# A change to a kernel

A Trainium2 kernel in Tile for eight cores. Each change is traced through the code before it is run; then its result is given, and at the end why.

## The inputs

From the reference program:

~~~python
D_MODEL = 1024
BATCH = 1
SEQ = 512
DEPTH = 1
HGRN_HEADS = 8
HGRN_DK = 128
HGRN_DV = 128
HGRN_WIDTH = HGRN_HEADS * HGRN_DK
HGRN_CHUNK = 64
CONV_CH = D_MODEL // 2
CONV_WIDTH = 31
N_EXPERTS = 16
N_GROUPS = 4
EXPERTS_PER_GROUP = N_EXPERTS // N_GROUPS
TOP_K = 2
EXPERT_FF = 512
IN_COLS = 4 * HGRN_WIDTH + 2 * CONV_CH + 2 * D_MODEL
EPS = 1e-6
kernel_name = "hgrn2_conformer_gated_moe_adaln"
_drawn_inputs = setup_float32
def setup_float32(seed: int = 0) -> dict:
    key = jax.random.key(0)
    ks = jax.random.split(key, 24)
    f32 = jnp.float32
    def nrm(k, shape, scale):
        return jax.random.normal(k, shape, f32) * scale
    H_DV = HGRN_HEADS * HGRN_DV
    return {
        "x": nrm(ks[0], (BATCH, SEQ, D_MODEL), 1.0),
        "c": nrm(ks[1], (BATCH, D_MODEL), 1.0),
        "w_ada": nrm(ks[2], (DEPTH, D_MODEL, 6 * D_MODEL), 0.5 * D_MODEL ** -0.5),
        "b_ada": nrm(ks[3], (DEPTH, 6 * D_MODEL), 0.02),
        "norm_mix_g": 1.0 + nrm(ks[4], (DEPTH, D_MODEL), 0.02),
        "w_in": nrm(ks[5], (DEPTH, D_MODEL, IN_COLS), D_MODEL ** -0.5),
        "hgrn_lb_logits": nrm(ks[6], (DEPTH, HGRN_WIDTH), 0.5),
        "hgrn_onorm_g": 1.0 + nrm(ks[7], (DEPTH, HGRN_HEADS, HGRN_DV), 0.02),
        "w_o_hgrn": nrm(ks[8], (DEPTH, H_DV, D_MODEL), H_DV ** -0.5),
        "conv_w": nrm(ks[9], (DEPTH, CONV_WIDTH, CONV_CH), CONV_WIDTH ** -0.5),
        "conv_b": nrm(ks[10], (DEPTH, CONV_CH), 0.02),
        "conv_ln_g": 1.0 + nrm(ks[11], (DEPTH, CONV_CH), 0.02),
        "conv_ln_b": nrm(ks[12], (DEPTH, CONV_CH), 0.02),
        "w_o_conv": nrm(ks[13], (DEPTH, CONV_CH, D_MODEL), CONV_CH ** -0.5),
        "w_out": nrm(ks[14], (DEPTH, D_MODEL, D_MODEL), D_MODEL ** -0.5),
        "norm_ffn_g": 1.0 + nrm(ks[15], (DEPTH, D_MODEL), 0.02),
        "w_router": nrm(ks[16], (D_MODEL, N_EXPERTS), D_MODEL ** -0.5),
        "router_bias": nrm(ks[17], (N_EXPERTS,), 0.01),
        "w_gate_e": nrm(ks[18], (DEPTH, N_EXPERTS, D_MODEL, EXPERT_FF), D_MODEL ** -0.5),
        "w_up_e": nrm(ks[19], (DEPTH, N_EXPERTS, D_MODEL, EXPERT_FF), D_MODEL ** -0.5),
        "w_down_e": nrm(ks[20], (DEPTH, N_EXPERTS, EXPERT_FF, D_MODEL), EXPERT_FF ** -0.5),
        "final_norm_g": 1.0 + nrm(ks[21], (D_MODEL,), 0.02),
    }
def setup_float32(seed=0):
    import zlib
    import numpy as np
    out = dict(_drawn_inputs(seed))
    spreads = {}
    factors = {'norm_mix_g': 4.899,
     'hgrn_onorm_g': 22.958,
     'conv_b': 34.136,
     'conv_ln_g': 51.424,
     'conv_ln_b': 64.0,
     'final_norm_g': 7.608,
     'norm_ffn_g': 8.0,
     'router_bias': 8.0}
    for name, (base, spread) in spreads.items():
        noise = np.random.default_rng([zlib.crc32(name.encode()), seed]).standard_normal(out[name].shape)
        drawn = base * np.exp(spread * noise) if base else spread * noise
        out[name] = __import__('jax').numpy.asarray(drawn.astype(out[name].dtype))
    for name, factor in factors.items():
        out[name] = (out[name] * factor).astype(out[name].dtype)
    return out
def setup_inputs():
    return {k: jnp.asarray(v).astype(jnp.bfloat16) for k, v in setup_float32(0).items()}
~~~

## The kernel

This version passes the check below.

~~~python
import numpy as np
from concourse import mybir
import concourse.bass as bass
BF = mybir.dt.bfloat16
F16 = mybir.dt.float16
F32 = mybir.dt.float32
FR = mybir.dt.float32r
AF = mybir.ActivationFunctionType
OP = mybir.AluOpType
AX = mybir.AxisListType
GROUPS = [list(range(8))]
EPS = 1e-6
def input_shard_spec():
    return {}
def _consts():
    u = np.arange(128)[:, None]
    t = np.arange(128)[None, :]
    mats = [(u == t)]
    for h in (2, 4, 8, 16, 32, 64):
        r = (t // (2 * h)) * 2 * h + h - 1
        mats.append(((t > r) & (u > r) & (u <= t)) | ((t <= r) & (u > t) & (u <= r)))
    mats.append(u <= t)
    mats.append(u > t)
    mats.append(np.ones((128, 128), bool))
    masks = [(u == t)]
    for h in (1, 2, 4, 8, 16, 32, 64):
        m = (u // (2 * h) == t // (2 * h)) & (u % (2 * h) < h) & (t % (2 * h) >= h)
        masks.append(m[:, (np.arange(128) % (2 * h)) >= h])
    id2 = (u % 64) == np.arange(64)[None, :]
    mats = np.concatenate(mats, 1)
    masks = np.concatenate(masks, 1)
    return mats.astype(np.float16), masks.astype(np.float16), id2.astype(np.float16)
def kernel(tc, ins, outs):
    ET = mybir.EngineType
    sb_cm = tc.sbuf_pool(name="sb", bufs=1)
    wk2_cm = tc.sbuf_pool(name="wk2", bufs=2)
    ps_cm = tc.psum_pool(name="ps", bufs=1)
    with sb_cm as sb, wk2_cm as wk2, ps_cm as ps:
        with tc.manual_schedule(engines={ET.PE, ET.Activation, ET.DVE, ET.SP, ET.Pool}):
            _body(tc, ins, outs, sb, wk2, ps)
def _body(tc, ins, outs, sb, wk2, ps):
    nc = tc.nc
    ET = mybir.EngineType
    V, A, G, PE, SP = nc.vector, nc.scalar, nc.gpsimd, nc.tensor, nc.sync
    out = outs[0]
    mats_np, masks_np, id2_np = _consts()
    mats_d = nc.inline_tensor(mats_np, name="c_mats")
    masks_d = nc.inline_tensor(masks_np, name="c_masks")
    id2_d = nc.inline_tensor(id2_np, name="c_id2")
    hg_cm = tc.sbuf_pool(name="hg", bufs=1)
    hg = hg_cm.__enter__()
    NB = {"F": 3, "D": 2, "S": 2, "O": 1}
    def bank(tag, dtype=F32, shape=(128, 512)):
        return ps.tile(list(shape), dtype, name="bank" + tag, tag="bank" + tag, bufs=NB[tag])
    bulk = []
    def ld(o, i, paced=True, depth=2):
        ins_ = SP.dma_start(out=o, in_=i)
        if paced:
            if len(bulk) >= depth:
                tc.add_manual_dep(ins_.ins, bulk[-depth].ins.name,
                                  mybir.DependencyInfo(mybir.DependencyClass.Sync, mybir.DependencyReason.DATA),
                                  reason="pace")
            bulk.append(ins_)
        return ins_
    win, w_ada, x = ins["w_in"], ins["w_ada"], ins["x"]
    xt = sb.tile([128, 4, 1024], BF, name="xt")
    for j in range(2):
        A.dma_start(out=xt[:, j], in_=x[0, j * 128 : (j + 1) * 128, :])
    crow = sb.tile([16, 128], BF, name="crow")
    SP.dma_start(out=crow[0:8, :], in_=ins["c"][0].rearrange("(k f) -> k f", f=128))
    SP.dma_start(out=crow[8:16, :], in_=ins["norm_mix_g"][0].rearrange("(k f) -> k f", f=128))
    pid = SP.partition_id()
    bada1 = sb.tile([1, 256], BF, name="bada1")
    SP.dma_start(out=bada1[:], in_=ins["b_ada"][0:1, bass.ds(pid * 256, 256)])
    wada1 = sb.tile([128, 8, 256], BF, name="wada1")
    SP.dma_start(out=wada1[:], in_=w_ada[0, :, bass.ds(pid * 256, 256)].rearrange("(k p) c -> p k c", p=128))
    W = sb.tile([128, 8, 7, 128], BF, name="W")
    def ldw(slot, col, n=128, off=0, **kw):
        return ld(W[:, :, slot, off : off + n],
           win[0, :, bass.ds(pid * n + col, n)].rearrange("(k p) c -> p k c", p=128), **kw)
    for j in range(2, 4):
        SP.dma_start(out=xt[:, j], in_=x[0, j * 128 : (j + 1) * 128, :])
    rows = sb.tile([32, 128], BF, name="rows")
    rowon = sb.tile([1, 128], BF, name="rowon")
    rows2 = sb.tile([33, 128], BF, name="rows2")
    G.memset(rows2[:], 0.0)
    rows3 = sb.tile([16, 64], BF, name="rows3")
    mats = sb.tile([128, 10, 128], F16, name="mats")
    masks = hg.tile([128, 576], F16, name="masks")
    id2 = sb.tile([128, 64], F16, name="id2")
    ldw(0, 1024, paced=False)
    def after(ins_, other):
        tc.add_manual_dep(ins_.ins, other.ins.name,
                          mybir.DependencyInfo(mybir.DependencyClass.Sync, mybir.DependencyReason.DATA),
                          reason="pace")
    def loads1(other):
        after(ldw(1, 2048, paced=False), other)
        for dup in range(2):
            SP.dma_start(out=rows2[1 - dup : 32 - dup, dup * 64 : dup * 64 + 64], in_=ins["conv_w"][0, :, bass.ds(pid * 64, 64)])
            SP.dma_start(out=rows2[32:33, dup * 64 : dup * 64 + 64], in_=ins["conv_b"][0:1, bass.ds(pid * 64, 64)])
        SP.dma_start(out=id2[:], in_=id2_d[:, :])
        ldw(2, 0, paced=False)
        ldw(6, 4096, 64, paced=False)
        ldw(6, 4608, 64, 64, paced=False)
        ld(mats[:], mats_d[:, :].rearrange("p (m t) -> p m t", t=128), paced=False)
        ldw(3, 3072, paced=False)
        ld(masks[:], masks_d[:, :], paced=False)
        ldw(4, 5120, paced=False)
        ldw(5, 6144, paced=False)
    bada2 = sb.tile([1, 512], BF, name="bada2")
    wada2 = sb.tile([128, 8, 512], BF, name="wada2")
    A.preload_act_table_set("natural_log_exp_and_others")
    onesb = sb.tile([128, 128], BF, name="onesb")
    V.memset(onesb[:], 1.0)
    eps_t = sb.tile([128, 2], F32, name="eps_t")
    V.memset(eps_t[:, 0:1], EPS)
    V.memset(eps_t[:, 1:2], 512 * EPS)
    ones = sb.tile([128, 128], F16, name="ones")
    V.memset(ones[:], 1.0)
    identb_t = sb.tile([128, 128], BF, name="identb")
    G.affine_select(identb_t[:], onesb[:], pattern=[[-1, 128]], compare_op=OP.is_equal, fill=0.0, base=0, channel_multiplier=1)
    identb = identb_t[:]
    ident_t = sb.tile([128, 128], F16, name="ident")
    G.affine_select(ident_t[:], ones[:], pattern=[[-1, 128]], compare_op=OP.is_equal, fill=0.0, base=0, channel_multiplier=1)
    ident = ident_t[:]
    U = hg.tile([128, 272], F16, name="U")
    G.memset(U[:], 0.0)
    onem = sb.tile([64, 64], FR, name="onem")
    G.memset(onem[:].bitcast(F32), -1.0 / 512)
    def warm(n, w=512):
        p = bank("D")
        for _ in range(n):
            PE.matmul(p[:, 0:w], lhsT=wz[:, 0:128], rhs=wz[:, 0:w], start=True, stop=True)
    wz = sb.tile([128, 512], BF, name="wz")
    V.memset(wz[:], 0.0)
    warm(6)
    pr = bank("F", BF, (128, 16))
    PE.transpose(pr[:], crow[:], identb[0:16, 0:16])
    ce = sb.tile([128, 8], F32, name="ce")
    A.activation(ce[:], pr[:, 0:8], AF.Exp, scale=-1.0)
    V.tensor_scalar_add(ce[:], ce[:], 1.0)
    V.reciprocal(ce[:], ce[:])
    cact = sb.tile([128, 8], F16, name="cact")
    V.tensor_tensor(cact[:], pr[:, 0:8], ce[:], OP.mult)
    gmix = sb.tile([128, 8], F32, name="gmix")
    V.tensor_copy(gmix[:], pr[:, 8:16])
    def matvec(wt, btile, n, p=None, js=None):
        if p is None:
            p = bank("F", F32, (128, n))
        for j in js or range(n):
            for k in range(8):
                PE.matmul(p[:, j : j + 1], lhsT=wt[:, k, j * 128 : (j + 1) * 128], rhs=cact[:, k : k + 1],
                          start=(k == 0), stop=False)
            PE.matmul(p[:, j : j + 1], lhsT=btile[0:1, j * 128 : (j + 1) * 128], rhs=ones[0:1, 0:1],
                      start=False, stop=True)
        return p
    m1s = sb.tile([128, 2], F32, name="m1s")
    m1 = sb.tile([128, 8, 2], F32, name="m1")
    m2 = sb.tile([128, 8, 4], F32, name="m2")
    uo = sb.tile([64, 8, 2, 32], FR, name="uo")
    oo = sb.tile([128, 8, 64], F16, name="oo")
    gates = [sb.tile([128, 8, 64], F32, name=f"gates{g}") for g in range(2)]
    class Block:
        def __init__(self, outs_, n):
            self.cm = tc.collective(replica_groups=GROUPS, shared_outs=outs_, sems=n)
            self.cc = self.cm.__enter__()
            self.n = 0
        def __call__(self, dst, src, **how):
            r = self.cc.sems[self.n]
            self.n += 1
            inc = self.cc.remote_dma_broadcast_einops(dst, src, remote_sem=r, **how)
            self.cc.wait_inc(r, inc, acquire=[dst])
        def close(self):
            self.cm.__exit__(None, None, None)
    xchg = Block([m1[:], uo[:], oo[:], gates[0][:], gates[1][:], m2[:]], 7)
    ss = sb.tile([128, 4], F32, name="ss")
    lr = sb.tile([128, 4], F32, name="lr")
    rx = sb.tile([128, 4], F32, name="rx")
    rxh = sb.tile([128, 4], BF, name="rxh")
    rxl = sb.tile([128, 4], F32, name="rxl")
    dg = hg.tile([128, 4, 2, 128], BF, name="dg")
    hT_t = sb.tile([128, 2, 8, 256], FR, name="hT", tag="hT")
    hT = [hT_t[:, 0], hT_t[:, 1]]
    def stat(j):
        junk = hg.tile([128, 1024], BF, name="junk", tag="junk", bufs=2)
        if j % 2 == 0:
            A.activation(junk[:], xt[:, j], AF.Square, accum_out=ss[:, j : j + 1])
        else:
            V.scalar_tensor_tensor(junk[:], xt[:, j], 1.0, xt[:, j], OP.mult, OP.mult, accum_out=ss[:, j : j + 1])
    def rstd(jp):
        c2 = slice(2 * jp, 2 * jp + 2)
        A.activation(lr[:, c2], ss[:, c2], AF.Ln, scale=1.0 / 1024, bias=eps_t[:, 0:1])
        A.activation(rx[:, c2], lr[:, c2], AF.Exp, scale=-0.5)
        V.tensor_copy(rxh[:, c2], rx[:, c2])
        V.tensor_tensor(rxl[:, c2], rx[:, c2], rxh[:, c2], OP.subtract)
        for j in (2 * jp, 2 * jp + 1):
            V.tensor_scalar_mul(dg[:, j, 0, :], identb, rx[:, j : j + 1])
            V.tensor_scalar_mul(dg[:, j, 1, :], identb, rxl[:, j : j + 1])
    def xT(jp, tags):
        banks = [bank(t, F32, (128, 2, 2, 128)) for t in tags]
        for k in range(8):
            for jj in range(2):
                j = 2 * jp + jj
                for s_ in range(2):
                    PE.matmul(banks[k // 2][:, k % 2, jj, :], lhsT=xt[:, j, k * 128 : (k + 1) * 128], rhs=dg[:, j, s_, :],
                              start=(k % 2 == 0 and jj == 0 and s_ == 0), stop=(s_ == 1), skip_group_check=True)
        return banks
    stat(0)
    stat(1)
    rstd(0)
    warm(6)
    p = matvec(wada1, bada1, 2)
    m1c = A.copy(m1s[:], p[:])
    xchg(m1[:], m1s[:], repeat="R p f -> S p R f")
    loads1(m1c)
    W32 = sb.tile([128, 8, 7, 128], FR, name="W32")
    for s_ in (0, 1, 2):
        G.tensor_copy(W32[:, :, s_, :], W[:, :, s_, :])
    b0 = xT(0, "DDSS")
    stat(2)
    stat(3)
    m1f = m1[:].rearrange("p r j -> p (r j)")
    sh1 = m1f[:, 0:8]
    A1 = sb.tile([128, 8], F32, name="A1")
    V.scalar_tensor_tensor(A1[:], m1f[:, 8:16], 1.0, gmix[:], OP.add, OP.mult)
    rstd(1)
    b1 = xT(1, "FFFO")
    for jp, bb in enumerate((b0, b1)):
        for k in range(8):
            src = bb[k // 2][:, k % 2].rearrange("p a b -> p (a b)")
            if k % 2 == 0 and (jp, k) != (0, 0):
                V.tensor_scalar(hT[jp][:, k], src, A1[:, k : k + 1], sh1[:, k : k + 1], OP.mult, OP.add)
            else:
                A.activation(hT[jp][:, k], src, AF.Identity, scale=A1[:, k : k + 1], bias=sh1[:, k : k + 1])
    pfi = [bank("S") for _ in range(2)]
    def tok_proj(js):
        for k in range(8):
            for j in js:
                PE.matmul(pfi[j // 2][:, (j % 2) * 256 : (j % 2) * 256 + 256], lhsT=hT[j // 2][:, k, (j % 2) * 128 : (j % 2) * 128 + 128],
                          rhs=W32[:, k, 0:2, :], start=(k == 0 and j % 2 == 0), stop=(k == 7), skip_group_check=True)
    woc = sb.tile([128, 4, 1024], BF, name="woc", tag="xt")
    who = sb.tile([128, 8, 1024], BF, name="who")
    wout = sb.tile([128, 8, 1024], BF, name="wout")
    xo = sb.tile([64, 1024], BF, name="xo")
    wrb = sb.tile([128, 8, 16], BF, name="wrb")
    rb = sb.tile([64, 16], BF, name="rb")
    for h in range(2):
        ld(woc[:, 2 * h : 2 * h + 2], ins["w_o_conv"][0, h * 256 : h * 256 + 256, :].rearrange("(r p) c -> p r c", p=128), paced=False)
    esel_np = np.zeros((8, 16, 2), np.float16)
    for r in range(8):
        esel_np[r, r, 0] = 1
        esel_np[r, r + 8, 1] = 1
    esel_d = nc.inline_tensor(esel_np, name="c_esel")
    iota_d = nc.inline_tensor(np.arange(1, 513, dtype=np.float16), name="c_iota")
    icol_d = nc.inline_tensor((np.arange(128)[:, None] + 128 * np.arange(4)[None, :] + 1).astype(np.float32), name="c_icol")
    tri_np = np.tile((np.tril(np.ones((4, 4)), -1) * -1e-30).reshape(1, 16), (64, 1)).astype(np.float32)
    tri_d = nc.inline_tensor(tri_np, name="c_tri")
    esel = sb.tile([16, 2], F16, name="esel")
    iota = sb.tile([128, 512], F16, name="iota")
    icol = sb.tile([128, 4], F32, name="icol")
    tri = sb.tile([64, 16], F32, name="tri")
    small = [
        lambda: SP.dma_start(out=rowon[:], in_=ins["hgrn_onorm_g"][0, bass.ds(pid, 1), :]),
        lambda: SP.dma_start(out=rows3[0:8, :], in_=ins["conv_ln_g"][0].rearrange("(k f) -> k f", f=64)),
        lambda: SP.dma_start(out=rows3[8:16, :], in_=ins["conv_ln_b"][0].rearrange("(k f) -> k f", f=64)),
        lambda: SP.dma_start(out=rows[0:8, :], in_=ins["norm_ffn_g"][0].rearrange("(k f) -> k f", f=128)),
        lambda: SP.dma_start(out=rows[8:16, :], in_=ins["final_norm_g"].rearrange("(k f) -> k f", f=128)),
        lambda: SP.dma_start(out=bada2[:], in_=ins["b_ada"][0:1, bass.ds(pid * 512 + 2048, 512)]),
        lambda: ld(xo[:], x[0, bass.ds(pid * 64, 64), :], paced=False),
        lambda: ld(wrb[:], ins["w_router"].rearrange("(k p) e -> p k e", p=128), paced=False),
        lambda: ld(rb[:], ins["router_bias"][:].partition_broadcast(64), paced=False),
        lambda: ld(iota[:], iota_d[:].partition_broadcast(128), paced=False),
        lambda: ld(icol[:], icol_d[:, :], paced=False),
        lambda: ld(esel[:], esel_d[bass.ds(pid, 1), :, :].rearrange("o e j -> (o e) j"), paced=False),
        lambda: ld(tri[:], tri_d[:, :], paced=False),
    ]
    big = [(who[:, 2 * h : 2 * h + 2], ins["w_o_hgrn"][0, h * 256 : h * 256 + 256, :].rearrange("(r p) c -> p r c", p=128)) for h in range(4)]
    big += [(wada2[:, h * 4 : h * 4 + 4],
             w_ada[0, h * 512 : h * 512 + 512, bass.ds(pid * 512 + 2048, 512)].rearrange("(k p) c -> p k c", p=128)) for h in range(2)]
    big += [(wout[:, 2 * h : 2 * h + 2], ins["w_out"][0, h * 256 : h * 256 + 256, :].rearrange("(r p) c -> p r c", p=128)) for h in range(4)]
    for o_, i_ in big:
        ld(o_, i_)
        for _ in range(2):
            if small:
                small.pop(0)()
    sp = hg.tile([128, 4, 128], F16, name="sp")
    vv = hg.tile([128, 4, 128], F16, name="vv")
    def fi(jj, w):
        return pfi[jj][:].rearrange("p (j w c) -> p j w c", j=2, w=2)[:, :, w, :]
    def logf_part(jj):
        cl = hg.tile([128, 2, 128], F32, name="t1", tag="t1", bufs=2)
        V.tensor_scalar(cl[:], fi(jj, 0), -44.0, None, OP.max)
        A.activation(cl[:], cl[:], AF.Exp, scale=-1.0)
        A.activation(sp[:, jj * 2 : jj * 2 + 2, :], cl[:], AF.Ln, bias=1.0)
    def vv_part(jj):
        t2 = hg.tile([128, 2, 128], F32, name="t2", tag="t2", bufs=2)
        A.activation(t2[:], fi(jj, 1), AF.Tanh, scale=0.5)
        V.scalar_tensor_tensor(vv[:, jj * 2 : jj * 2 + 2, :], t2[:], 1.0, fi(jj, 1), OP.add, OP.mult)
    def proj_mm(p, slot, ks):
        for k in ks:
            for hf in range(2):
                PE.matmul(p[:, hf * 256 : hf * 256 + 256], lhsT=W32[:, k, slot, :], rhs=hT[hf][:, k, :],
                          start=(k == 0 and hf == 0), stop=(k == 7), skip_group_check=True)
    qT = hg.tile([128, 512], FR, name="qT")
    kT = hg.tile([128, 512], FR, name="kT")
    po = bank("O")
    def decay(terms):
        p = bank("D")
        for j in range(4):
            for n, (src, m) in enumerate(terms[j]):
                PE.matmul(p[:, j * 128 : (j + 1) * 128], lhsT=sp[:, src, :],
                          rhs=(ident if m == 0 else mats[:, m, :]),
                          start=(n == 0), stop=(n == len(terms[j]) - 1))
        return p
    terms = {0: [[(j, 0)] for j in range(4)]}
    for li in range(1, 7):
        terms[li] = [[(j, li)] for j in range(4)]
    terms[7] = [[(0, 8)], [(1, 7)], [(2, 8)], [(3, 7)]]
    terms[8] = [[(0, 8), (1, 9)], [(1, 8)], [(2, 7)], [(3, 7), (2, 9)]]
    nmm = [0]
    total = 4 + 4 + 6 * 4 + 2 + 2
    def omm(s, tcols, P_):
        PE.matmul(tcols, lhsT=vv[:, s, :], rhs=P_, start=(nmm[0] == 0), stop=(nmm[0] == total - 1),
                  skip_group_check=True)
        nmm[0] += 1
    dps, Xs, Ps, Es, sps = {}, {}, {}, {}, {}
    def D(l):
        dps[l] = decay(terms[l])
    def E(l):
        Es[l] = hg.tile([128, 512], F32, name="E", tag="E", bufs=4)
        A.activation(Es[l][:], dps[l][:], AF.Exp, scale=-1.0)
    def halves(t, h):
        v = t[:].rearrange("p (b two h) -> p b two h", two=2, h=h)
        return v[:, :, 0, :], v[:, :, 1, :]
    def X(l, first=None):
        Xt = hg.tile([128, 512], F16, name="X", tag="X", bufs=4)
        Xs[l] = Xt
        h = 1 << l
        x0_, x1_ = halves(Xt, h)
        e0_, e1_ = halves(Es[l], h)
        (first or G).tensor_tensor(x0_, halves(kT, h)[0], e0_, OP.mult)
        V.tensor_tensor(x1_, halves(qT, h)[1], e1_, OP.mult)
    def second(ap, l, j):
        h = 1 << l
        return ap[:, j * 128 : (j + 1) * 128].rearrange("p (b two h) -> p b two h", two=2, h=h)[:, :, 1, :]
    def S(l):
        p = bank("S")
        sps[l] = p
        for j in range(4):
            c = slice(j * 128, (j + 1) * 128)
            if l == "d":
                PE.matmul(p[:, c], lhsT=kT[:, c], rhs=qT[:, c], start=True, stop=True)
            elif l <= 6:
                PE.matmul(p[:, j * 64 : j * 64 + 64], lhsT=(kT if l == 0 else Xs[l])[:, c], rhs=second(Xs[l], l, j),
                          start=True, stop=True)
        if l == 7:
            for b in range(2):
                PE.matmul(p[:, b * 128 : (b + 1) * 128], lhsT=Xs[l][:, b * 256 : b * 256 + 128],
                          rhs=Xs[l][:, b * 256 + 128 : b * 256 + 256], start=True, stop=True)
        if l == 8:
            for s_ in range(2):
                PE.matmul(p[:, s_ * 256 : (s_ + 1) * 256], lhsT=Xs[l][:, s_ * 128 : (s_ + 1) * 128],
                          rhs=Xs[l][:, 256:512], start=True, stop=True)
    def P(l):
        p = sps[l]
        if l == "d":
            t = hg.tile([128, 4, 128], F16, name="Pd", tag="Pd", bufs=1)
            V.tensor_tensor(t[:], p[:].rearrange("p (j t) -> p j t", j=4),
                            masks[:, 0:128].unsqueeze(1).to_broadcast([128, 4, 128]), OP.mult)
        elif l <= 6:
            t = hg.tile([128, 4, 64], F16, name="P", tag="P", bufs=2)
            V.tensor_tensor(t[:], p[:, 0:256].rearrange("p (j t) -> p j t", j=4),
                            masks[:, 128 + l * 64 : 192 + l * 64].unsqueeze(1).to_broadcast([128, 4, 64]), OP.mult)
        elif l == 7:
            t = hg.tile([128, 2, 128], F16, name="P7", tag="P", bufs=2)
            V.tensor_copy(t[:], p[:, 0:256].rearrange("p (j t) -> p j t", j=2))
        else:
            t = hg.tile([128, 2, 256], F16, name="P8", tag="Pd", bufs=1)
            A.copy(t[:], p[:].rearrange("p (j t) -> p j t", j=2))
        Ps[l] = t
    def O(l):
        t = Ps[l]
        if l == "d":
            for j in range(4):
                omm(j, po[:, j * 128 : (j + 1) * 128], t[:, j, :])
        elif l <= 6:
            for j in range(4):
                omm(j, second(po, l, j), t[:, j, :])
        elif l == 7:
            for b in range(2):
                omm(2 * b, po[:, b * 256 + 128 : b * 256 + 256], t[:, b, :])
        else:
            for s_ in range(2):
                omm(s_, po[:, 256:512], t[:, s_, :])
    tok_proj((0, 1))
    pr2 = bank("F", BF, (128, 34))
    PE.transpose(pr2[:, 0:33], rows2[:], identb[0:33, 0:33])
    tok_proj((2, 3))
    logf_part(0)
    wT = sb.tile([128, 34], F32, name="wT")
    V.tensor_copy(wT[:, 0:33], pr2[:, 0:33])
    V.tensor_copy(W32[:, :, 6, :], W[:, :, 6, :])
    cdiag = hg.tile([128, 16, 2, 64], F16, name="cdiag")
    for p_ in range(2):
        G.tensor_tensor(cdiag[:, :, p_, :], id2[:].unsqueeze(1).to_broadcast([128, 16, 64]),
                        wT[:, 1 - p_ : 33 - p_ : 2].unsqueeze(2).to_broadcast([128, 16, 64]), OP.mult)
    pq = bank("F")
    proj_mm(pq, 2, range(8))
    G.tensor_copy(W32[:, :, 3, :], W[:, :, 3, :])
    logf_part(1)
    A.preload_act_table_set("exp_and_others")
    D(0)
    D(1)
    pcab = bank("F")
    proj_mm(pcab, 6, range(8))
    vv_part(0)
    V.tensor_copy(qT[:], pq[:])
    vv_part(1)
    E(0)
    V.tensor_scalar(kT[:], Es[0][:], -1.0, 1.0, OP.mult, OP.add)
    E(1)
    X0 = hg.tile([128, 512], FR, name="X0")
    Xs[0] = X0
    V.tensor_tensor(halves(X0, 1)[1], halves(qT, 1)[1], halves(Es[0], 1)[1], OP.mult)
    X(1)
    D(2)
    S("d")
    S(0)
    D(3)
    E(2)
    tb = hg.tile([64, 512], F32, name="tb")
    A.activation(tb[:], pcab[64:128, :], AF.Tanh, scale=0.5)
    E(3)
    P("d")
    P(0)
    X(2)
    D(4)
    E(4)
    pog = bank("F")
    proj_mm(pog, 3, range(4))
    S(1)
    tbv = tb[:].rearrange("p (s two) -> p s two", two=2)
    cav = pcab[0:64, :].rearrange("p (s two) -> p s two", two=2)
    for q in range(2):
        V.scalar_tensor_tensor(U[q * 64 : q * 64 + 64, 15:271], tbv[:, :, q], 1.0, cav[:, :, q], OP.add, OP.mult)
    P(1)
    O("d")
    O(0)
    D(5)
    E(5)
    X(3)
    S(2)
    P(2)
    O(1)
    pc = bank("F", F32, (128, 256))
    def conv_mm(rng):
        for i in rng:
            PE.matmul(pc[:], lhsT=cdiag[:, i].rearrange("p a b -> p (a b)"), rhs=U[:, i : i + 256],
                      start=(i == 0), stop=(i == 15))
    conv_mm(range(0, 8))
    D(6)
    E(6)
    X(4)
    S(3)
    P(3)
    O(2)
    X(5)
    conv_mm(range(8, 16))
    us = hg.tile([128, 256], FR, name="us")
    V.tensor_scalar(us[:], pc[:], 0.5, wT[:, 32:33], OP.mult, OP.add)
    for p_ in range(2):
        xchg(uo[:, :, p_, :], us[p_ * 64 : p_ * 64 + 64, :].rearrange("p (s t) -> p s t", s=8),
             rearrange="R p S t -> S p R t")
    D(7)
    E(7)
    S(4)
    P(4)
    O(3)
    D(8)
    E(8)
    X(6)
    proj_mm(pog, 3, range(4, 8))
    sog = hg.tile([128, 512], F32, name="sog")
    A.activation(sog[:], pog[:], AF.Tanh, scale=0.5)
    A.preload_act_table_set("natural_log_exp_and_others")
    S(5)
    P(5)
    O(4)
    X(7)
    S(6)
    P(6)
    O(5)
    X(8, V)
    G.tensor_copy(W32[:, :, 4, :], W[:, :, 4, :])
    G.tensor_copy(W32[:, :, 5, :], W[:, :, 5, :])
    pr = bank("F", BF, (128, 34))
    PE.transpose(pr[:, 0:16], rows[0:16, :], identb[0:16, 0:16])
    PE.transpose(pr[:, 32:33], rowon[:], identb[0:1, 0:1])
    PE.transpose(pr[0:64, 16:32], rows3[:], identb[0:16, 0:16])
    cols = sb.tile([128, 34], F32, name="cols")
    S(7)
    P(7)
    O(6)
    S(8)
    P(8)
    O(7)
    pm = bank("D", F32, (64, 64))
    for r in range(8):
        PE.matmul(pm[:], lhsT=onem[:], rhs=uo[:, r].rearrange("p a b -> p (a b)"), start=(r == 0), stop=(r == 7))
    O(8)
    assert nmm[0] == total
    V.tensor_copy(cols[:, 0:16], pr[:, 0:16])
    V.tensor_scalar_mul(cols[:, 32:33], pr[:, 32:33], 0.25)
    V.tensor_scalar_mul(cols[0:64, 16:32], pr[0:64, 16:32], 0.25)
    gffn, gfin, gon, lng, lnb = cols[:, 0:8], cols[:, 8:16], cols[:, 32:33], cols[0:64, 16:24], cols[0:64, 24:32]
    uof = uo[:].rearrange("p r a b -> p r (a b)")
    uc = sb.tile([64, 8, 64], F32, name="uc")
    sq = sb.tile([128, 512], BF, name="sq")
    rn = hg.tile([128, 512], F32, name="rn", tag="X0")
    og = sb.tile([128, 512], F16, name="og")
    pss = bank("S")
    TH = [slice(0, 256), slice(256, 512)]
    A.activation(sq[:], po[:], AF.Square)
    V.scalar_tensor_tensor(sog[:], sog[:], 1.0, pog[:], OP.add, OP.mult)
    V.tensor_tensor(uc[:], uof, pm[:].unsqueeze(1).to_broadcast([64, 8, 64]), OP.add)
    usq = sb.tile([64, 8, 64], BF, name="usq")
    V.tensor_tensor(sog[:], sog[:], po[:], OP.mult)
    pga = bank("F")
    proj_mm(pga, 4, range(2))
    for h in TH:
        PE.matmul(pss[:, h], lhsT=onesb[:], rhs=sq[:, h], start=True, stop=True)
    A.activation(usq[:], uc[:], AF.Square)
    A.activation(rn[:], pss[:], AF.Ln, scale=1.0 / 128, bias=eps_t[:, 1:2])
    for h in TH:
        A.activation(rn[:, h], rn[:, h], AF.Exp, scale=-0.5)
        V.scalar_tensor_tensor(og[:, h], sog[:, h], gon, rn[:, h], OP.mult, OP.mult)
    xchg(oo[:], og[:].rearrange("p (s t) -> p s t", s=8), rearrange="R p S t -> S p R t")
    hg_cm.__exit__(None, None, None)
    mo_cm = tc.sbuf_pool(name="mo", bufs=1)
    mo = mo_cm.__enter__()
    sgs = [[mo.tile([128, 2, 512], BF, name=f"sg{e}{i}") for i in range(2)] for e in range(2)]
    for e in range(2):
        for t_ in sgs[e]:
            G.memset(t_[:], 0.0)
    proj_mm(pga, 4, range(2, 8))
    pm2 = bank("D", F32, (64, 64))
    for r in range(8):
        PE.matmul(pm2[:], lhsT=onesb[0:64, 0:64], rhs=usq[:, r, :], start=(r == 0), stop=(r == 7))
    ru = sb.tile([64, 64], F32, name="ru")
    A.activation(ru[:], pm2[:], AF.Ln, scale=1.0 / 512, bias=eps_t[0:64, 0:1])
    A.activation(ru[:], ru[:], AF.Exp, scale=-0.5)
    A.preload_act_table_set("exp_and_others")
    pgb = bank("F")
    pm2v = bank("S", F32, (128, 4))
    for q in range(4):
        proj_mm(pgb, 5, range(2 * q, 2 * q + 2))
        matvec(wada2, bada2, 4, pm2v, [q])
    gsend = sb.tile([128, 2, 512], F32, name="gsend")
    def gate(g, p):
        A.activation(gsend[:, g], p[:], AF.Tanh, scale=0.5)
        xchg(gates[g][:], gsend[:, g].rearrange("p (s t) -> p s t", s=8), rearrange="R p S t -> S p R t")
    V.tensor_tensor(uc[:], uc[:], ru[:].unsqueeze(1).to_broadcast([64, 8, 64]), OP.mult)
    V.tensor_tensor(uc[:], uc[:], lng.unsqueeze(2).to_broadcast([64, 8, 64]), OP.mult)
    V.tensor_tensor(uc[:], uc[:], lnb.unsqueeze(2).to_broadcast([64, 8, 64]), OP.add)
    gate(0, pga)
    ut = sb.tile([64, 8, 64], F32, name="ut")
    A.activation(ut[:], uc[:], AF.Tanh, scale=2.0)
    m2s = sb.tile([128, 4], F32, name="m2s")
    A.copy(m2s[:], pm2v[:])
    xchg(m2[:], m2s[:], repeat="R p f -> S p R f")
    uf = sb.tile([128, 4, 64], F16, name="uf")
    for par in range(2):
        for p_ in range(2):
            c = slice(p_ * 32, p_ * 32 + 32)
            V.scalar_tensor_tensor(uf[par * 64 : par * 64 + 64, :, p_::2], ut[:, par::2, c], 1.0, uc[:, par::2, c], OP.add, OP.mult)
    gate(1, pgb)
    last_gate = xchg.cc.last_trigger
    A.preload_act_table_set("natural_log_exp_and_others")
    xchg.close()
    h2T = [sb.tile([128, 4, 8, 64], BF, name=f"h2T{i}", tag=("gsend" if i == 0 else "wada1")) for i in range(2)]
    combT = sb.tile([16, 8, 64], F16, name="combT")
    wr = sb.tile([128, 8, 16], FR, name="wr")
    G.tensor_copy(wr[:], wrb[:])
    ys = mo.tile([128, 2, 4, 1024], BF, name="ys")
    xch2 = Block([h2T[0][:], h2T[1][:], combT[:]], 3)
    for n in range(6):
        blk = ys[:, n % 2, 1 + n // 2, :]
        if n < 3:
            A.activation(blk.rearrange("p (a f) -> p a f", a=2), iota[:].unsqueeze(1).to_broadcast([128, 2, 512]), AF.Copy, scale=0.0)
        else:
            G.memset(blk, 0.0)
    m2f = m2[:].rearrange("p r j -> p (r j)")
    g1, sh2, g2 = m2f[:, 0:8], m2f[:, 8:16], m2f[:, 24:32]
    def bc(v, n=8):
        return v.unsqueeze(2).to_broadcast([128, n, 64])
    def bt(v, n=8):
        return v.unsqueeze(1).to_broadcast([128, n, 64])
    def flat(ap):
        return ap.rearrange("p a b -> p (a b)")
    H = [slice(0, 4), slice(4, 8)]
    pya = bank("F", F32, (128, 8, 64))
    pyb = bank("F", F32, (128, 8, 64))
    ma = sb.tile([128, 8, 64], F32, name="ma")
    mb = sb.tile([128, 8, 64], F32, name="mb")
    mg = sb.tile([128, 8, 64], F16, name="mg")
    for d in range(8):
        for r in range(8):
            PE.matmul(pya[:, d, :], lhsT=who[:, r, d * 128 : (d + 1) * 128], rhs=oo[:, r, :],
                      start=(r == 0), stop=(r == 7))
    pxo = bank("S", BF, (128, 8, 64))
    for d in range(8):
        PE.transpose(pxo[:, d, :], xo[:, d * 128 : (d + 1) * 128], identb[0:64, 0:64])
    xoT = sb.tile([128, 8, 64], BF, name="xoT")
    A.copy(xoT[:], pxo[:])
    for d in range(8):
        for r in range(4):
            PE.matmul(pyb[:, d, :], lhsT=woc[:, r, d * 128 : (d + 1) * 128], rhs=uf[:, r, :],
                      start=(r == 0), stop=(r == 3))
    V.scalar_tensor_tensor(flat(ma[:]), flat(gates[0][:]), 1.0, flat(pya[:]), OP.add, OP.mult)
    for h in H:
        V.scalar_tensor_tensor(flat(mb[:, h]), flat(gates[1][:, h]), 1.0, flat(pyb[:, h]), OP.add, OP.mult)
        V.tensor_tensor(mg[:, h], ma[:, h], mb[:, h], OP.add)
    A2 = sb.tile([128, 8], F32, name="A2")
    V.scalar_tensor_tensor(A2[:], m2f[:, 16:24], 1.0, gffn, OP.add, OP.mult)
    sh2b = sb.tile([128, 8, 64], FR, name="sh2b")
    V.tensor_copy(sh2b[:], bc(sh2))
    x2 = sb.tile([128, 8, 64], F32, name="x2")
    x2A = sb.tile([128, 8, 64], FR, name="x2A")
    sqx = sb.tile([128, 8, 64], BF, name="sqx", tag="sq")
    pmo = [bank("F", F32, (128, 4, 64)) for _ in range(2)]
    for i in range(2):
        for d in range(4):
            for r in range(8):
                PE.matmul(pmo[i][:, d, :], lhsT=wout[:, r, (4 * i + d) * 128 : (4 * i + d + 1) * 128], rhs=mg[:, r, :],
                          start=(d == 0 and r == 0), stop=(r == 7), skip_group_check=True)
    psh = bank("S", F32, (64, 16))
    for k in range(8):
        PE.matmul(psh[:], lhsT=sh2b[:, k, :], rhs=wr[:, k, :], start=(k == 0), stop=(k == 7))
    c64 = sb.tile([64, 16], F32, name="c64")
    A.copy(c64[:], psh[:])
    plg = bank("D", F32, (64, 16))
    pqc = bank("D", F32, (64, 1))
    pq_ = bank("S", F32, (128, 64))
    for i, h in enumerate(H):
        for d in range(4):
            V.scalar_tensor_tensor(x2[:, 4 * i + d], pmo[i][:, d], g1[:, 4 * i + d : 4 * i + d + 1], xoT[:, 4 * i + d], OP.mult, OP.add)
        A.activation(sqx[:, h], x2[:, h], AF.Square)
        V.tensor_tensor(x2A[:, h], x2[:, h], bc(A2[:, h], 4), OP.mult)
        for k in range(4 * i, 4 * i + 4):
            PE.matmul(pqc[:], lhsT=sqx[:, k, :], rhs=onesb[:, 0:1], start=(k == 0), stop=(k == 7))
        for k in range(4 * i, 4 * i + 4):
            PE.matmul(plg[:], lhsT=x2A[:, k, :], rhs=wr[:, k, :], start=(k == 0), stop=(k == 7))
        for k in range(4 * i, 4 * i + 4):
            PE.matmul(pq_[:], lhsT=onesb[:], rhs=sqx[:, k, :], start=(k == 0), stop=(k == 7))
    def rms(pq, shape, name):
        rr_ = sb.tile(shape, F32, name=name)
        A.activation(rr_[:], pq[:], AF.Ln, scale=1.0 / 1024, bias=eps_t[0 : shape[0], 0:1])
        A.activation(rr_[:], rr_[:], AF.Exp, scale=-0.5)
        return rr_
    rc = rms(pqc, [64, 1], "rc")
    rr = rms(pq_, [128, 64], "rr")
    wg = sb.tile([128, 2, 8, 512], BF, name="wg", tag="W32")
    wu = sb.tile([128, 2, 8, 512], BF, name="wu", tag="hT")
    wd = sb.tile([128, 2, 4, 1024], BF, name="wd", tag="who")
    def expert(w_, e):
        return ins[w_][0, bass.ds(pid + 8 * e, 1)]
    def load_gu(e, w_, n_, h, **kw):
        return ld(w_[:, e, h * 4 : h * 4 + 4],
                  expert(n_, e)[:, h * 512 : h * 512 + 512, :].rearrange("o (k p) f -> p (o k) f", p=128), **kw)
    gu = [(e, w_, n_, h) for e in range(2) for w_, n_ in ((wg, "w_gate_e"), (wu, "w_up_e")) for h in range(2)]
    for n, a_ in enumerate(gu[:5]):
        i_ = load_gu(*a_)
        if n == 0:
            after(i_, last_gate)
    def late_loads():
        i_ = load_gu(*gu[5])
        after(i_, xch2.cc.last_trigger)
        for a_ in gu[6:]:
            load_gu(*a_)
        for e in range(2):
            for h in range(2):
                ld(wd[:, e, h * 2 : h * 2 + 2],
                   expert("w_down_e", e)[:, h * 256 : h * 256 + 256, :].rearrange("o (k p) f -> p (o k) f", p=128))
    z = sb.tile([64, 16], F32, name="z")
    V.scalar_tensor_tensor(z[:], plg[:], rc[:, 0:1], c64[:], OP.mult, OP.add)
    h2 = sb.tile([128, 8, 64], BF, name="h2")
    for i, h in enumerate(H):
        G.tensor_tensor(h2[:, h], x2A[:, h], bt(rr[:], 4), OP.mult)
        xch2(h2T[i][:], h2[:, h], repeat="R p k t -> S p k R t")
    sc = sb.tile([64, 16], F32, name="sc")
    A.activation(sc[:], z[:], AF.Exp, scale=-1.0)
    V.tensor_scalar_add(sc[:], sc[:], 1.0)
    V.reciprocal(sc[:], sc[:])
    sel = sb.tile([64, 16], F32, name="sel")
    V.tensor_tensor(sel[:], sc[:], rb[:], OP.add)
    def rank(v, ng):
        df = sb.tile([64, ng, 4, 4], F32, name=f"df{ng}")
        V.tensor_tensor(df[:], v.unsqueeze(2).to_broadcast([64, ng, 4, 4]), v.unsqueeze(3).to_broadcast([64, ng, 4, 4]), OP.subtract)
        dv = df[:].rearrange("p g i j -> p g (i j)")
        V.tensor_tensor(dv, dv, tri[:].unsqueeze(1).to_broadcast([64, ng, 16]), OP.is_gt)
        cnt = sb.tile([64, ng, 4], F32, name=f"cnt{ng}")
        V.tensor_reduce(cnt[:], df[:], axis=AX.X, op=OP.add)
        return cnt
    sel3 = sel[:].rearrange("p (g i) -> p g i", g=4)
    sc3 = sc[:].rearrange("p (g i) -> p g i", g=4)
    cnt = rank(sel3, 4)
    sm = sb.tile([64, 4, 4], F32, name="sm")
    V.scalar_tensor_tensor(sm[:], cnt[:], 1.5, sel3, OP.is_lt, OP.mult)
    gs = sb.tile([64, 1, 4], F32, name="gs")
    V.tensor_reduce(gs[:, 0, :], sm[:], axis=AX.X, op=OP.add)
    cnt2 = rank(gs[:], 1)
    m = sb.tile([64, 4, 4], F32, name="m")
    V.scalar_tensor_tensor(m[:], cnt2[:, 0, :].unsqueeze(2).to_broadcast([64, 4, 4]), 0.5, sc3, OP.is_lt, OP.mult)
    wsum = sb.tile([64, 1], F32, name="wsum")
    V.scalar_tensor_tensor(m[:], cnt[:], 1.5, m[:], OP.is_lt, OP.mult, accum_out=wsum[:])
    V.reciprocal(wsum[:], wsum[:])
    comb = sb.tile([64, 16], F16, name="comb")
    V.tensor_scalar_mul(comb[:], m[:].rearrange("p g i -> p (g i)"), wsum[:, 0:1])
    pct = bank("D", F16, (16, 64))
    PE.transpose(pct[:], comb[:], ident[0:64, 0:64])
    cts = sb.tile([16, 64], F16, name="cts")
    V.tensor_copy(cts[:], pct[:])
    xch2(combT[:], cts[:], repeat="R e t -> S e R t")
    late_loads()
    xch2.close()
    cyc = ["F", "D", "F", "S", "F", "D", "S"]
    ci = [0]
    def nxt(dt=F32, shape=(128, 512)):
        ci[0] += 1
        return bank(cyc[(ci[0] - 1) % 7], dt, shape)
    h2tok = sb.tile([128, 4, 1024], BF, name="h2tok", tag="wada2")
    for i in range(2):
        for c in range(4):
            pt = nxt(BF, (128, 512))
            for k in range(4):
                PE.transpose(pt[:, k * 128 : (k + 1) * 128], h2T[i][:, k, 2 * c : 2 * c + 2, :].rearrange("p r t -> p (r t)"), identb)
            if i == 1 and c % 2:
                V.tensor_copy(h2tok[:, c, i * 512 : i * 512 + 512], pt[:])
            else:
                A.copy(h2tok[:, c, i * 512 : i * 512 + 512], pt[:])
    A.preload_act_table_set("silu_and_others")
    x2h = sb.tile([128, 8, 64], F16, name="x2h")
    G.tensor_copy(x2h[:], x2[:])
    ctf = combT[:].rearrange("e r t -> e (r t)")
    pcc = bank("O", F32, (128, 4, 10))
    for c in range(4):
        PE.matmul(pcc[:, c, 0:2], lhsT=ctf[:, c * 128 : (c + 1) * 128], rhs=esel[:], start=(c == 0), stop=True,
                  skip_group_check=True)
    mk = sb.tile([128, 4, 2], F16, name="mk")
    V.tensor_scalar(mk[:], pcc[:, :, 0:2], 0.0, None, OP.is_gt)
    cmb = sb.tile([128, 4, 2], F16, name="cmb")
    V.tensor_copy(cmb[:], pcc[:, :, 0:2])
    prk = bank("D", F32, (128, 8, 2))
    for c in range(8):
        for c2 in range(c % 4 + 1):
            PE.matmul(prk[:, c, :], lhsT=(mats[:, 7, :] if c2 == c else ones[:]), rhs=mk[:, c2, :],
                      start=(c == 0), stop=(c2 == c % 4), skip_group_check=True)
    slf = sb.tile([128, 4, 2], F32, name="slf")
    V.tensor_tensor(slf[:], prk[:, 0:4, :], mk[:], OP.mult)
    slh = sb.tile([128, 4, 2], F16, name="slh")
    pwarm = nxt()
    for _ in range(7):
        PE.matmul(pwarm[:], lhsT=ident, rhs=iota[:], start=True, stop=True)
    cnt32 = sb.tile([1, 16], mybir.dt.int32, name="cnt32")
    fl = sb.tile([1, 2, 3], F32, name="fl")
    V.tensor_scalar(cnt32[0:1, 0:2], prk[0:1, 7, :], 1.0, None, OP.max)
    V.tensor_scalar(cnt32[0:1, 8:14], prk[0:1, 4:7, :].rearrange("p a b -> p (a b)"), 1.0, None, OP.max)
    V.tensor_tensor(fl[:], prk[0:1, 7, :].unsqueeze(2).to_broadcast([1, 2, 3]),
                    iota[0:1, 127:511:128].unsqueeze(1).to_broadcast([1, 2, 3]), OP.is_gt)
    V.tensor_scalar(cnt32[0:1, 2:8], fl[:].rearrange("p a b -> p (a b)"), 511.0, 1.0, OP.mult, OP.add)
    V.tensor_copy(slh[:], slf[:])
    Pt = [sb.tile([128, 4, 512], BF, name=f"Pg{e}", tag=("xt" if e else "W")) for e in range(2)]
    for e in range(2):
        for c in range(4):
            V.tensor_scalar(Pt[e][:, c, :], iota[:], slf[:, c, e : e + 1], None, OP.is_equal)
    def dyn(eng, et, n):
        _, vals = nc.values_load_multi_w_load_instructions(
            cnt32[0:1, 0:n], engines=[et], min_val=1, max_val=512,
            skip_runtime_bounds_check_because="counts of 512 tokens, clamped to 1..512 when they are made")
        regs = [eng.shape_register(i) for i in range(n)]
        for q in range(0, n, 4):
            eng.move_shape(regs[q : q + 4], [[(1, v)] for v in vals[q : q + 4]])
        return regs
    pr_ = dyn(PE, ET.PE, 14)
    pn, pfl, pcum = pr_[0:2], pr_[2:8], pr_[8:14]
    ar_ = dyn(A, ET.Activation, 8)
    an, afl = ar_[0:2], ar_[2:8]
    vr_ = dyn(V, ET.DVE, 8)
    vn, vfl = vr_[0:2], vr_[2:8]
    hs_t = sb.tile([128, 2, 8, 512], BF, name="hs", tag="wout")
    hs = [hs_t[:, e] for e in range(2)]
    for e in range(2):
        for k in range(8):
            p = nxt()
            for c in (3, 2, 1, 0):
                n_ = pn[e] if c == 3 else pcum[c * 2 + e]
                PE.matmul(p[:].shape_from_register(n_), lhsT=h2tok[:, c, k * 128 : (k + 1) * 128],
                          rhs=Pt[e][:, c, :].shape_from_register(n_), start=(c == 3), stop=(c == 0), skip_group_check=True)
            if k % 2:
                A.activation(hs[e][:, k, :].shape_from_register(an[e]), p[:].shape_from_register(an[e]), AF.Identity, bias=sh2[:, k : k + 1])
            else:
                V.tensor_scalar(hs[e][:, k, :].shape_from_register(vn[e]), p[:].shape_from_register(vn[e]), sh2[:, k : k + 1], None, OP.add)
    pcs = bank("O", F32, (128, 8))
    for e in range(2):
        for c in range(4):
            for t_ in range(4):
                PE.matmul(pcs[:, e * 4 + c : e * 4 + c + 1], lhsT=Pt[e][:, t_, c * 128 : (c + 1) * 128], rhs=cmb[:, t_, e : e + 1],
                          start=(e == 0 and c == 0 and t_ == 0), stop=(t_ == 3), skip_group_check=True)
    yR = [sb.tile([128, 8, 2, 64], BF, name=f"yR{i}", tag=t_) for i, t_ in enumerate(("ma", "mb", "uc", "ut"))]
    oall = [sb.tile([64, 8, 512], BF, name=f"oall{i}", tag=("wada2" if i == 0 else "W")) for i in range(2)]
    xch3 = Block([y_[:] for y_ in yR] + [oall[0][:], oall[1][:]], 6)
    cs = sb.tile([128, 8], F32, name="cs")
    V.tensor_copy(cs[:], pcs[:])
    PT = mo.tile([128, 2, 4, 512], BF, name="PT")
    for e in range(2):
        pr_ = nxt()
        for c in range(4):
            PE.matmul(pr_[:, c * 128 : (c + 1) * 128], lhsT=slh[:, c, e : e + 1].to_broadcast([128, 128]), rhs=ident,
                      start=(c == 0), stop=True, skip_group_check=True)
        slr = mo.tile([128, 512], F16, name=f"slr{e}")
        A.copy(slr[:], pr_[:])
        for c in range(4):
            G.tensor_scalar(PT[:, e, c, :], slr[:], icol[:, c : c + 1], None, OP.is_equal)
    a_ = [mo.tile([128, 4, 512], BF, name=f"a{e}") for e in range(2)]
    for e in range(2):
        for f in range(4):
            pg, pu = nxt(), nxt()
            for w_, p in ((wg, pg), (wu, pu)):
                for k in range(8):
                    PE.matmul(p[:].shape_from_register(pn[e]), lhsT=w_[:, e, k, f * 128 : (f + 1) * 128],
                              rhs=hs[e][:, k, :].shape_from_register(pn[e]), start=(k == 0), stop=(k == 7))
            sg = sgs[e][f % 2]
            A.activation(sg[:, 0, :].shape_from_register(an[e]), pg[:].shape_from_register(an[e]), AF.Silu)
            V.tensor_copy(sg[:, 1, :].shape_from_register(vn[e]), pu[:].shape_from_register(vn[e]))
            V.tensor_tensor(a_[e][:, f, :], sg[:, 0, :], sg[:, 1, :], OP.mult)
    def fit(ap, regs, e, c):
        return ap if c == 0 else ap.shape_from_register(regs[e * 3 + c - 1])
    order = [(0, 0), (1, 0)] + [(e, c) for c in range(1, 4) for e in range(2)]
    for e, c in order:
        for h in range(2):
            p = nxt()
            for f in range(4):
                PE.matmul(fit(p[:], pfl, e, c), lhsT=a_[e][:, f, c * 128 : (c + 1) * 128],
                          rhs=fit(wd[:, e, f, h * 512 : h * 512 + 512], pfl, e, c), start=(f == 0), stop=(f == 3))
            o_ = ys[:, e, c, h * 512 : h * 512 + 512]
            if h == 0:
                A.activation(fit(o_, afl, e, c), fit(p[:], afl, e, c), AF.Copy, scale=cs[:, e * 4 + c : e * 4 + c + 1])
            else:
                V.tensor_scalar(fit(o_, vfl, e, c), fit(p[:], vfl, e, c), cs[:, e * 4 + c : e * 4 + c + 1], None, OP.mult)
    A.preload_act_table_set("natural_log_exp_and_others")
    yT = [sb.tile([128, 2, 512], BF, name=f"yT{i}", tag=t_) for i, t_ in enumerate(("gsend", "wada1", "gates0", "gates1"))]
    px3 = bank("O")
    for i in range(4):
        for d in range(2 * i, 2 * i + 2):
            p = nxt()
            for n, (e, c) in enumerate(order):
                PE.matmul(fit(p[:], pfl, e, c), lhsT=ys[:, e, c, d * 128 : (d + 1) * 128],
                          rhs=fit(PT[:, e, c, :], pfl, e, c), start=(n == 0), stop=(n == 7))
            if d % 2 == 0:
                V.tensor_scalar_mul(yT[i][:, d % 2, :], p[:], g2[:, d : d + 1])
            else:
                A.mul(yT[i][:, d % 2, :], p[:], g2[:, d : d + 1])
        xch3(yR[i][:], yT[i][:].rearrange("p k (s t) -> p k s t", s=8), rearrange="R p k S t -> S p R k t")
    sq3 = sb.tile([128, 8, 64], BF, name="sq3")
    x3 = sb.tile([128, 8, 64], BF, name="x3")
    px3v = px3[:].rearrange("p (k t) -> p k t", k=8)
    pot = bank("F", BF, (64, 8, 128))
    pq3 = bank("D", F32, (64, 1))
    for i in range(4):
        h = slice(2 * i, 2 * i + 2)
        cs_ = slice(i * 128, i * 128 + 128)
        PE.matmul(px3[:, cs_], lhsT=ident, rhs=x2h[:, h].rearrange("p k t -> p (k t)"), start=(i == 0), stop=False,
                  skip_group_check=True)
        for r in range(8):
            PE.matmul(px3[:, cs_], lhsT=ident, rhs=yR[i][:, r].rearrange("p k t -> p (k t)"), start=False,
                      stop=(r == 7), skip_group_check=True)
    for i in range(2):
        h = slice(4 * i, 4 * i + 4)
        A.activation(sq3[:, h], px3v[:, h], AF.Square)
        V.tensor_tensor(x3[:, h], px3v[:, h], bc(gfin[:, h], 4), OP.mult)
        for k in range(4 * i, 4 * i + 4):
            PE.matmul(pq3[:], lhsT=sq3[:, k, :], rhs=onesb[:, 0:1], start=(k == 0), stop=(k == 7))
        for k in range(4 * i, 4 * i + 4):
            PE.transpose(pot[:, k, :], x3[:, k, :], identb)
    rc3 = rms(pq3, [64, 1], "rc3")
    orow = [sb.tile([64, 512], BF, name=f"orow{i}") for i in range(2)]
    for i in range(2):
        src = pot[:, 4 * i : 4 * i + 4].rearrange("p k c -> p (k c)")
        if i == 0:
            A.activation(orow[i][:], src, AF.Copy, scale=rc3[:, 0:1])
        else:
            V.tensor_scalar_mul(orow[i][:], src, rc3[:, 0:1])
        xch3(oall[i][:], orow[i][:], repeat="R p f -> S p R f")
        SP.dma_start(out=out[0, :, i * 512 : i * 512 + 512].rearrange("(r p) f -> p r f", r=8), in_=oall[i][:])
    xch3.close()
    mo_cm.__exit__(None, None, None)
~~~

## The check

Each version is built for the chip and then run in the instruction-level simulator with its race detector on. The run must end, and the outputs must be finite and agree with the reference within bounds. A version can fail by a data race, a semaphore race, a deadlock, NaN or inf, wrong values, a read of memory that it has not written, or a refusal by the build. The simulator fills memory that was never written with NaN and refuses most reads of bytes that still belong to an earlier tile. Tile gives a tile its slot at its first write; tiles of one tag take their slots in the order in which the code first writes them, while other ready work may be reordered; a deadlock over slots is found when the kernel is built. The race detector takes semaphore waits and drains, with what follows from them, as order. Queue order serves between TensorE's matmuls and transposes, except in the row-tile case below; on another engine it does not order a compute instruction's write after an earlier compute instruction's read, whatever the distance. It also counts as data races, when nothing orders them, two engines on one PSUM bank and 32-partition quadrant, reads included; two matmuls from different row tiles of one tiling mode into one bank and quadrant; and two Pool instructions in which different Q7 cores both read or both write the same 16 partitions, the cores being counted from each operand's start partition. A wait on an engine's compute instruction covers its earlier compute instructions. Most reads of SBUF or PSUM bytes last written under another tensor's name are refused, padding included.

## Change 1, to the kernel above

~~~diff
--- before.py
+++ after.py
@@ -1,6 +1,9 @@
 import numpy as np
 from concourse import mybir
 import concourse.bass as bass
+from concourse.libnrt import PhysicalAddress
+from concourse.libnrt_rust import logical_to_physical_core_id
+from concourse.kernels.custom_comms.operand import get_peer_info
 BF = mybir.dt.bfloat16
 F16 = mybir.dt.float16
 F32 = mybir.dt.float32
@@ -807,8 +810,8 @@
                 PE.matmul(pcs[:, e * 4 + c : e * 4 + c + 1], lhsT=Pt[e][:, t_, c * 128 : (c + 1) * 128], rhs=cmb[:, t_, e : e + 1],
                           start=(e == 0 and c == 0 and t_ == 0), stop=(t_ == 3), skip_group_check=True)
     yR = [sb.tile([128, 8, 2, 64], BF, name=f"yR{i}", tag=t_) for i, t_ in enumerate(("ma", "mb", "uc", "ut"))]
-    oall = [sb.tile([64, 8, 512], BF, name=f"oall{i}", tag=("wada2" if i == 0 else "W")) for i in range(2)]
-    xch3 = Block([y_[:] for y_ in yR] + [oall[0][:], oall[1][:]], 6)
+    oall = [wada2[0:64], W[0:64, :, 0:4, :].rearrange("p r a b -> p r (a b)")]
+    xch3 = Block([y_[:] for y_ in yR] + [oall[0], oall[1]], 6)
     cs = sb.tile([128, 8], F32, name="cs")
     V.tensor_copy(cs[:], pcs[:])
     PT = mo.tile([128, 2, 4, 512], BF, name="PT")
@@ -890,7 +893,23 @@
             A.activation(orow[i][:], src, AF.Copy, scale=rc3[:, 0:1])
         else:
             V.tensor_scalar_mul(orow[i][:], src, rc3[:, 0:1])
-        xch3(oall[i][:], orow[i][:], repeat="R p f -> S p R f")
-        SP.dma_start(out=out[0, :, i * 512 : i * 512 + 512].rearrange("(r p) f -> p r f", r=8), in_=oall[i][:])
+    cc = xch3.cc
+    so = cc.sems[4:6]
+    for arm in tc.SwitchCoreId([mybir.EngineType.Pool], n=512):
+        rank = arm.logical % 8
+        dst = PhysicalAddress.from_phys(logical_to_physical_core_id(arm.logical - rank, arm.node_id_4), node_id=arm.node_id_4)
+        peer = get_peer_info(arm.pa, dst)
+        for i in range(2):
+            cc.remote_dma(oall[i][:, rank], orow[i][:], remote_sem=so[i], pid=peer.peer_pid,
+                          routing_id=peer.peer_routing_id, dma_engine_mask=peer.peer_dma_mask)
+        if rank == 0:
+            tot = 0
+            for r in range(8):
+                src = PhysicalAddress.from_phys(logical_to_physical_core_id(arm.logical + r, arm.node_id_4), node_id=arm.node_id_4)
+                tot += bin(get_peer_info(src, dst).peer_dma_mask).count("1")
+            for i in range(2):
+                cc.wait_inc(so[i], tot, acquire=[oall[i]])
+    for i in range(2):
+        SP.dma_start(out=out[0, :, i * 512 : i * 512 + 512].rearrange("(r p) f -> p r f", r=8), in_=oall[i])
     xch3.close()
     mo_cm.__exit__(None, None, None)
~~~

### Trace

1. The hunks in order.
 - Imports: three names for physical core addresses and peer routing. No buffer is touched.
 - `oall`: two tiles with tags "wada2" and "W" become views. `oall[0] = wada2[0:64]` and `oall[1] = W[0:64, :, 0:4, :].rearrange("p r a b -> p r (a b)")`. `xch3` receives these views as shared outputs and still asks for 6 semaphores.
 - Tail: the two `xch3(oall[i][:], ...)` broadcasts and the per-half SP DMAs go. In their place is a `SwitchCoreId` block on Pool with `cc.remote_dma` into `oall[i][:, rank]`, semaphores `so = cc.sems[4:6]`, and a `wait_inc` only where `rank == 0`. After it, two SP DMAs read `oall[i]` on every core.

2. Shapes of the new views. `wada2` is `[128, 8, 512]` BF, so `wada2[0:64]` is `[64, 8, 512]`. `W` is `[128, 8, 7, 128]`, and slots 0:4 give 4 × 128 = 512 contiguous elements per r, so the rearranged view is `[64, 8, 512]` with an r step of 896. `oall[i][:, rank]` is `[64, 512]`, the shape of `orow[i]`. The output view `"(r p) f -> p r f", r=8` is `[64, 8, 512]` for 512 tokens. Shapes agree, the partitions come from dim 0 in each, and the operands of the remote copy lie in SBUF. This closes.

3. Semaphores. `xch3` makes 6. The loop `for i in range(4)` calls `xch3(yR[i][:], ...)` four times, so `self.n` goes 0, 1, 2, 3 and uses `sems[0]` to `sems[3]`. `cc.sems[4:6]` are the other two, one per half. On rank 0, `tot` sums the bits of the eight peers' masks, r = 0 to 7, and each of the two waits uses that total. Each half has its own semaphore, so a half cannot fill the other's count. Whether the increment of one remote copy equals the number of mask bits is in the body of `remote_dma`, which is left out; no verdict rests on it.

4. Ranks other than 0. They run the remote copies and skip the wait, then run `SP.dma_start(out=..., in_=oall[i])`. Nobody writes their `oall` bytes in the tail, since `dst` is the core `arm.logical - rank`, rank 0 of the group. What they would read is whatever the named tile held last. Question: who wrote those bytes last, and under which name? This leads to the tags.

5. Tag "wada2". In order of first write:
 - `wada2 = sb.tile([128, 8, 512], BF, name="wada2")`, default tag wada2, first written by the `big` loads `ld(o_, i_)`, and read by `matvec(wada2, bada2, 4, pm2v, [q])`.
 - `h2tok = sb.tile([128, 4, 1024], BF, name="h2tok", tag="wada2")`, first written by `A.copy(h2tok[:, c, ...], pt[:])`.
 Before the change a third tile followed, `oall0`, with the same tag. The pool is `tc.sbuf_pool(name="sb", bufs=1)`, so the tag has one slot. Both tiles are 8 × 512 × 2 = 8192 bytes and 4 × 1024 × 2 = 8192 bytes per partition, the whole slot.

6. When does `wada2` leave its slot? Its release depends on all of its accessors. Before the change the last accessor was the matvec with q = 3, which precedes `h2tok`'s first copy, so the slot came free. After the change the accessors of `wada2` include the `wait_inc(..., acquire=[oall[0]])` and `SP.dma_start(out=out[...], in_=oall[0])` at the very end. A slice is a view of the same tile and not a new tile, so the release moves behind the final SP DMA.

7. Could `h2tok` still take the slot? It needs the release of step 6 before its first write. What does the final remote copy, in the switch block ahead of that SP read, need? Following the data: `h2tok` is the `lhsT` of the matmuls that make `hs`; `hs` feeds pg and pu, then `a_`, then `ys`, then `yT`; `xch3(yR[i][:], yT[i][:]...)` fills `yR`; `yR` is summed into `px3`; `px3` gives `x3`, `pot` and then `orow`; `orow[i]` is the source of the remote copy. So the accesses that delay the release of `wada2` wait for `h2tok`, and `h2tok` waits for that release. That is a cycle with one slot and no second buffer.

8. Could another order avoid it? Tiles of one tag are first written in code order, and `wada2`'s first write by the early loads is far before `h2tok`'s. Queue order makes it no better: the Activation copies into `h2tok` stand before everything downstream. Reordering other ready work does not help, since the edges in step 7 are data edges. The cycle holds on every schedule.

9. Tag "W". `W` is first written by `ldw(0, 1024, paced=False)`; then `Pt[0]` has `tag=("xt" if e else "W")`, so e = 0 takes tag "W" with one slot. `Pt[0]` is written by `V.tensor_scalar(Pt[e][:, c, :], iota[:], ...)` and is the `rhs` of the matmuls for `hs[0]`. `W` is now accessed by `oall[1]` at the end as well. The same cycle appears: `Pt[0]` waits for `W`'s release, which waits for an output read that depends on `Pt[0]`. A second and independent instance.

10. Could the views be exempt because `xch3` lists them as shared outputs? `shared_outs` names the buffers that peers write; the SP DMA still has `in_=oall[i]` as an ordinary tile read, which is an accessor in any case. The local read, held behind the tail by the `wait_inc` with its `acquire`, closes the cycle of steps 7 and 9.

11. The removed blocks. The old calls brought `wait_inc` on each core; only rank 0 now has it. On other ranks the SP read has no new writer of the bytes (step 4), so it would output old weight bytes or, if the slot had changed owner, be refused. Both come later than the build. Whether the other cores' outputs are compared is not shown.

12. PSUM and space. No PSUM bank is altered. The two `oall` tiles shared existing slots, so SBUF does not grow: tag "W" keeps `W` at 8 × 7 × 128 × 2 = 14336 bytes, larger than `Pt[0]` at 4096. This closes.

13. Weighing. Certain on every schedule and met first: the slot cycle in tags "wada2" and "W", found when the kernel is built. Later and conditional: stale or refused reads of `oall` on ranks 1 to 7. An error raised earlier, while `SwitchCoreId` or the peer lookup is traced, cannot be shown from the printed lines. The forecast is a deadlock over slots reported by the build.

Verdict before the run: it deadlocks (chance of passing: 4 in 100).

### Result

The version deadlocked.

~~~text
concourse.bass_interp.DeadlockException: Deadlock detected!
Tile h2tok_1195 (needed by I-1201, InstTensorCopy from kernel.py::743) is waiting for a slot of tag 'wada2' of pool 'sb' (bufs=1); all of that tag's slots are held by wada2_133.
Tile bankF_1238 (needed by I-1239, InstMatmult from kernel.py::739) is waiting for a slot of tag 'bankF' (without tag= or offset=, a tile's tag is its name) of pool 'ps' (bufs=3); all of that tag's slots are held by bankF_1196, bankF_1208, bankF_1220.
If the tiles on a line above must be live at the same time, raise bufs= for their tag or give some of them another tag.
Core 0, ins I-1207, InstTensorCopy from kernel.py::743 deadlocked waiting for instruction I-1201, InstTensorCopy from kernel.py::743 to start in instruction I-1207
Core 0, ins I-1213, InstTensorCopy from kernel.py::743 deadlocked waiting for instruction I-1207, InstTensorCopy from kernel.py::743 to start in instruction I-1213
Core 0, ins I-1240, InstMatmult from kernel.py::739 deadlocked waiting for instruction I-1239, InstMatmult from kernel.py::739 to start in instruction I-1240
Core 0, ins I-1241, InstMatmult from kernel.py::739 deadlocked waiting for instruction I-1239, InstMatmult from kernel.py::739 to start in instruction I-1241
Core 0, ins I-1242, InstMatmult from kernel.py::739 deadlocked waiting for instruction I-1239, Ins
~~~

## Trying a fix

Steps 5 to 8 found this fault: `h2tok_1195`, needed by I-1201, waits for tag 'wada2', held by `wada2_133`. The bankF line (`bankF_1238`, I-1239) follows from the stalled copies, and step 9's 'W' is the same slip. The message is cut inside its last line.

~~~diff
--- before.py
+++ after.py
@@ -811,5 +811,7 @@
                           start=(e == 0 and c == 0 and t_ == 0), stop=(t_ == 3), skip_group_check=True)
     yR = [sb.tile([128, 8, 2, 64], BF, name=f"yR{i}", tag=t_) for i, t_ in enumerate(("ma", "mb", "uc", "ut"))]
-    oall = [wada2[0:64], W[0:64, :, 0:4, :].rearrange("p r a b -> p r (a b)")]
+    oall = [sb.tile([64, 8, 512], BF, name=f"oall{i}", tag=("wada2" if i == 0 else "W"))[:] for i in range(2)]
+    for o_ in oall:
+        G.memset(o_, 0.0)
     xch3 = Block([y_[:] for y_ in yR] + [oall[0], oall[1]], 6)
     cs = sb.tile([128, 8], F32, name="cs")
~~~

Separate `oall` tiles let `wada2` and `W` leave their slots after their early readers, so both cycles go, at no extra space. The memsets stand before `xch3` opens, so ranks 1 to 7 read bytes written under the right name. Risks remain: the mask total against the real increments, whether the collective orders peers' pushes behind the memset, and whether the zero output of ranks 1 to 7 is compared. Passing is somewhat more likely than not. Chance of passing: 66 in 100.

The patched version passed the check.

The run confirms that both slots come free in time; the patched version was not run on a chip. The patch cures the fault for the check and keeps the gather onto rank 0. It gives up the views, and adds two Pool memsets that wait for the readers of `h2tok` and `Pt[0]`. The new tiles and the memsets were not tested apart. The mask total the forecast doubted did not fail. What orders the peers' pushes behind rank 0's memsets is in left-out lines of the collective; the run shows only that no race was reported.

## Why change 1 failed

The rule that decides the case: Tile releases a tile only after all its accessors, and a view of a tile counts as that tile. With `bufs=1` the next tile of the tag cannot be written before that release. The slot rule comes from the text of the check and the message; the accessor rule from Tile's stated behaviour. In the first kernel `oall0` and `oall1` were separate tiles, so `wada2` and `W` ended early.

On a chip. The build stops while the instructions are being ordered, so no program exists and nothing reaches a chip.

The trace in hindsight. The forecast was right. Steps 6 and 7 decided it: a slice keeps its tile alive, and the tail's data come from `h2tok`. Step 4's "skip the wait", taken up again in step 11, is not right: `wait_inc` itself executes nothing, and the SP read after the join waits on every core, because the join pads the counts of the other arms up to rank 0's total.

The result settles the "wada2" cycle of steps 5 to 8. The "W" cycle of step 9 follows from the same code, but the printed part of the message does not name it; the patched version has neither.

The concern of steps 4 and 11, that ranks 1 to 7 have no new writer of `oall`, is met in the patched version by the memsets: those ranks read zeros under the name of the right tile, and it passed. Rank 0's read is covered by the wait after the join. Step 3's increment and step 10's `shared_outs` rested on left-out code.

To carry over. When a fresh tile is replaced by a view of an older one, check whether a later tile of the same one-slot tag must be written before the view's last use, and whether that use depends on the later tile.
